# A change to a kernel

A Trainium2 kernel in Tile. Each change is traced through the code before it is run; then its result is given, and at the end why.

## The inputs

From the reference program:

~~~python
D_MODEL = 1024
BATCH = 1
SEQ = 512
DEPTH = 2
N_META = 16
N_MIXERS = 2
SB_HEADS = 16
SB_HEAD_DIM = D_MODEL // SB_HEADS
Q_BLOCK = 128
LRU_WIDTH = D_MODEL
LRU_BLOCKS = 8
LRU_BLOCK_DIM = LRU_WIDTH // LRU_BLOCKS
CONV_WIDTH = 4
LRU_C = 8.0
D_FF = 4 * D_MODEL
EPS = 1e-6
N_SB_LAYERS = (DEPTH + 1) // 2
N_LRU_LAYERS = DEPTH // 2
kernel_name = "hybrid_stickbreak_rglru_meta"
_drawn_inputs = setup_inputs
def setup_inputs(seed: int = 0) -> dict:
    key = jax.random.key(seed)
    ks = jax.random.split(key, 20)
    f32 = jnp.float32
    D = D_MODEL
    def nrm(k, shape, scale):
        return jax.random.normal(k, shape, f32) * scale
    a0 = jax.random.uniform(ks[11], (N_LRU_LAYERS, LRU_WIDTH), f32, 0.9, 0.999)
    return {
        "x": nrm(ks[0], (BATCH, SEQ, D), 1.0),
        "meta_tokens": nrm(ks[1], (N_META, D), 1.0),
        "norm_mix": 1.0 + nrm(ks[2], (DEPTH, D), 0.02),
        "norm_mlp": 1.0 + nrm(ks[3], (DEPTH, D), 0.02),
        "sb_w_qkv": nrm(ks[4], (N_SB_LAYERS, D, 3 * D), D ** -0.5),
        "sb_w_o": nrm(ks[5], (N_SB_LAYERS, D, D), D ** -0.5),
        "lru_w_in": nrm(ks[6], (N_LRU_LAYERS, D, 2 * LRU_WIDTH), D ** -0.5),
        "lru_conv_w": nrm(ks[7], (N_LRU_LAYERS, CONV_WIDTH, LRU_WIDTH), CONV_WIDTH ** -0.5),
        "lru_conv_b": nrm(ks[8], (N_LRU_LAYERS, LRU_WIDTH), 0.01),
        "lru_w_rg": nrm(ks[9], (N_LRU_LAYERS, LRU_BLOCKS, LRU_BLOCK_DIM, LRU_BLOCK_DIM), LRU_BLOCK_DIM ** -0.5),
        "lru_b_rg": nrm(ks[10], (N_LRU_LAYERS, LRU_WIDTH), 0.01),
        "lru_w_ig": nrm(ks[12], (N_LRU_LAYERS, LRU_BLOCKS, LRU_BLOCK_DIM, LRU_BLOCK_DIM), LRU_BLOCK_DIM ** -0.5),
        "lru_b_ig": nrm(ks[13], (N_LRU_LAYERS, LRU_WIDTH), 0.01),
        "lru_lambda": jnp.log(a0) - jnp.log1p(-a0),
        "lru_w_out": nrm(ks[14], (N_LRU_LAYERS, LRU_WIDTH, D), LRU_WIDTH ** -0.5),
        "mlp_w_up": nrm(ks[15], (DEPTH, D, D_FF), D ** -0.5),
        "mlp_w_down": nrm(ks[16], (DEPTH, D_FF, D), D_FF ** -0.5),
        "norm_final": 1.0 + nrm(ks[17], (D,), 0.02),
    }
def setup_inputs(seed=0):
    import zlib
    import numpy as np
    out = dict(_drawn_inputs(seed))
    spreads = {}
    factors = {'norm_mix': 3.06,
     'lru_conv_b': 26.629,
     'lru_b_rg': 149.399,
     'lru_b_ig': 78.94,
     'norm_final': 23.411,
     'norm_mlp': 4.435}
    for name, (base, spread) in spreads.items():
        noise = np.random.default_rng([zlib.crc32(name.encode()), seed]).standard_normal(out[name].shape)
        drawn = base * np.exp(spread * noise) if base else spread * noise
        out[name] = __import__('jax').numpy.asarray(drawn.astype(out[name].dtype))
    for name, factor in factors.items():
        out[name] = (out[name] * factor).astype(out[name].dtype)
    return out
~~~

## The kernel

This version passes the check below. Parts that the changes do not touch are left out, as marked.

~~~python
from contextlib import ExitStack
import concourse.bass as bass
import concourse.tile as tile
from concourse import mybir
from concourse._compat import with_exitstack
F32 = mybir.dt.float32
F32R = mybir.dt.float32r
AF = mybir.ActivationFunctionType
ALU = mybir.AluOpType
PSUM = bass.MemoryType.PSUM
P = 128
KC = 8
NM = 16
S = 512
T = NM + S
HT = T // 2
# ... lines 17 to 20 left out
ALL = ((0, HT), (HT, HT))
REAL = ((NM, S),)
(V_MIX0, V_MLP0, V_MIX1, V_MLP1, V_FIN) = range(0, 40, 8)
# ... lines 24 to 26 left out
HP = 400
W3, W2, W1, W0 = 304, 272, 400, 512
@with_exitstack
def tile_hybrid_trunk(ctx: ExitStack, tc: tile.TileContext, h0, vec, wqk, wv, wo, wob,
# ... lines 31 to 33 left out
    const = ctx.enter_context(tc.tile_pool(name="const", bufs=1))
    xsp = ctx.enter_context(tc.tile_pool(name="xsp", bufs=1))
    hsp = ctx.enter_context(tc.tile_pool(name="hsp", bufs=2))
    wp = ctx.enter_context(tc.tile_pool(name="wp", bufs=2))
    stp = ctx.enter_context(tc.tile_pool(name="stp", bufs=1))
    def f32(ap):
        return ap.bitcast(F32)
    def split(src, hi, lo, hi_eng=None, lo_eng=None):
        if hi_eng is None or hi_eng is act:
            act.activation(out=hi, in_=src, func=AF.Copy)
        else:
            hi_eng.tensor_copy(out=hi, in_=src)
        (lo_eng or dve).tensor_tensor(out=lo, in0=src, in1=f32(hi), op=ALU.subtract)
    runs = {"set": None, "before": [], "now": []}
    def after(ins, earlier):
        for i in earlier:
            tc.add_manual_dep(ins.ins, i.ins.name,
                              mybir.DependencyInfo(mybir.DependencyClass.NoSync, mybir.DependencyReason.DATA),
                              reason="table set order")
    def table(out, in_, func, tset, **kw):
        if runs["set"] != tset:
            runs["before"], runs["now"], runs["set"] = runs["now"], [], tset
            if tset == "natural_log_exp_and_others":
                pre = act.preload_act_table_set(tset)
                after(pre, runs["before"])
                runs["before"] = [pre]
        ins = act.activation(out=out, in_=in_, func=func, **kw)
        after(ins, runs["before"])
        runs["now"].append(ins)
        return ins
# ... lines 64 to 69 stand in the diff
        lo = wp.tile([P, KC * P], F32R, tag="wlo", name="wlo")
        split(raw[:, :n], hi[:, :n], lo[:, :n], hi_eng, lo_eng)
        return hi, lo
    def mm(o, lhsT, rhs, start, stop):
# ... lines 74 to 89 stand in the diff
    xl = [xsp.tile([P, T], F32R, name=f"xl{c}") for c in range(KC)]
    xs = {"h": xh, "l": xl}
    def xs_write(c, h_c, g0, c0=0):
        xh, xl = xs["h"], xs["l"]
        g = vecs[:, g0 + c:g0 + c + 1]
        act.activation(out=xh[c][:, c0:T], in_=h_c[:, c0:T], func=AF.Copy, scale=g)
        dve.scalar_tensor_tensor(out=xl[c][:, c0:T], in0=h_c[:, c0:T], scalar=g, in1=f32(xh[c][:, c0:T]),
                                 op0=ALU.mult, op1=ALU.subtract)
    ones = const.tile([P, P], F32, name="ones")
    dve.memset(ones, -1.0)
    eps = const.tile([P, 1], F32, name="eps")
    dve.memset(eps, EPS)
    class Norm:
        def __init__(self, c0=0):
            self.c0, self.first = c0, True
            self.acc = stp.tile([P, T], F32, tag="acc", name="acc")
        def add(self, c, h_c):
            c0 = self.c0
            if self.first:
                self.first = False
                act.activation(out=self.acc[:, c0:T], in_=h_c[:, c0:T], func=AF.Square)
            else:
                sq = stp.tile([P, T], F32, tag="sq", name="sq")
                act.activation(out=sq[:, c0:T], in_=h_c[:, c0:T], func=AF.Square)
                dve.tensor_tensor(out=self.acc[:, c0:T], in0=self.acc[:, c0:T], in1=sq[:, c0:T], op=ALU.add)
        def finish(self, ps, cols):
            rstd = stp.tile([P, T], F32, tag="rstd", name="rstd")
            for i, (c0, w) in enumerate(cols):
                pe.matmul(out=ps[i], lhsT=ones, rhs=self.acc[:, c0:c0 + w], start=True, stop=True)
                table(out=rstd[:, c0:c0 + w], in_=ps[i], func=AF.Sqrt, tset=SQRT, scale=-1.0 / (KC * P), bias=eps)
                dve.reciprocal(out=rstd[:, c0:c0 + w], in_=rstd[:, c0:c0 + w])
            return rstd
    cc = const.tile([P, 8], F32, name="cc")
    xs_mlp0 = []
    hs = [None, None]
    def h_chunk(c):
        return hs[c // 4][:, c % 4, :]
    def attention_layer():
        ap_ = ctx_a.enter_context(tc.tile_pool(name="attn", bufs=1))
        gps = ctx_a.enter_context(tc.tile_pool(name="gps", bufs=2, space=PSUM))
        zps = ctx_a.enter_context(tc.tile_pool(name="zps", bufs=4, space=PSUM))
        ops = ctx_a.enter_context(tc.tile_pool(name="ops", bufs=1, space=PSUM))
        def gtile():
            return gps.tile([P, S], F32, tag="g", name="g")
        def ztile():
            return zps.tile([P, S], F32, tag="z", name="z")
# ... lines 136 to 149 stand in the diff
            nrm.add(c, h_chunk(c))
        ident = ap_.tile([P, P], F32R, name="ident")
        ntri = ap_.tile([P, P], F32R, name="ntri")
        nones = ap_.tile([P, P], F32R, name="nones")
        m3 = ap_.tile([P, W3], F32R, name="m3")
        m2 = ap_.tile([P, W2], F32R, name="m2")
        m0 = ap_.tile([P, 256], F32R, name="m0")
        def aff(t, base, mult, step, op, fill):
            pool.affine_select(out=t, in_=t, pattern=[[step, t.shape[1]]], base=base,
                               channel_multiplier=mult, compare_op=op, fill=fill)
        scr = tmp("sp", 7)
        t_ = scr[:, 0:P]
        pool.memset(t_, 1.0)
        aff(t_, 0, 1, -1, ALU.is_equal, 0.0)
# ... lines 164 to 166 left out
        pool.tensor_copy(out=nones, in_=t_)
# ... lines 168 to 171 left out
        aff(t_, NM, -1, 1, ALU.is_gt, NEG)
        pool.tensor_copy(out=m0, in_=t_)
        scr = tmp("sp", 7)
        t_ = scr[:, 0:W2]
        pool.memset(t_, 0.0)
        aff(t_, 0, -1, 1, ALU.is_gt, NEG)
        pool.tensor_copy(out=m2, in_=t_)
        scr = tmp("sp", 7)
        pool.memset(scr[:, 0:W3], 0.0)
        aff(scr[:, 0:256], -112, -1, 1, ALU.is_gt, NEG)
        aff(scr[:, 256:272], 0, -1, 1, ALU.is_gt, NEG)
        aff(scr[:, 272:288], 112, -1, 1, ALU.is_gt, NEG)
        aff(scr[:, 272:288], -112, 1, 0, ALU.is_ge, NEG)
        pool.tensor_copy(out=m3, in_=scr[:, 0:W3])
        win0 = (0, 128, 256, 384, T - P)
        rstd8 = ap_.tile([P, T], F32, name="rstd8")
        rtok = ap_.tile([P, 5], F32, name="rtok")
# ... lines 189 to 205 stand in the diff
                gemm([g[:, 0:n]], [(c0, n)],
                     [(hi[:, k * P:(k + 1) * P], lo[:, k * P:(k + 1) * P], xh[k], xl[k]) for k in range(KC)])
                gs.append(g)
            return gs
        def qk_out(gs, scale):
            t = ap_.tile([P, T], F32, tag="qk32", name="qk32", bufs=2)
            for g, (c0, n) in zip(gs, ALL):
                with tc.high_priority(HP):
                    dve.tensor_tensor(out=t[:, c0:c0 + n], in0=g[:, 0:n], in1=scale[:, c0:c0 + n], op=ALU.mult)
            return t
        lo_h, hi_h = slice(0, 64), slice(64, 128)
        sides = ((lo_h, hi_h), (hi_h, lo_h))
        def put_q(t):
            q = vqp.tile([P, 2, 2, T], F32R, tag="q", name="q")
            for e, (own, oth) in enumerate(sides):
                act.activation(out=q[own, e, 0, :], in_=t[own, :], func=AF.Copy)
                dve.tensor_tensor(out=q[own, e, 1, :], in0=t[own, :], in1=f32(q[own, e, 0, :]), op=ALU.subtract)
                nc.sync.dma_start(out=f32(q[oth, e, :, :]), in_=f32(q[own, e, :, :]))
            return q
        def put_k(t):
            kk = ap_.tile([P, 2, T], F32R, tag="k", name="k", bufs=2)
            for e, (own, oth) in enumerate(sides):
                act.activation(out=kk[own, e, :], in_=t[own, :], func=AF.Copy)
                dve.tensor_tensor(out=kk[oth, e, :], in0=t[own, :], in1=f32(kk[own, e, :]), op=ALU.subtract)
            return kk
        def make_qk(p):
            t = qk_out(qk_mm(p, gtile), rstd8)
            with tc.high_priority(HP):
                q = put_q(t)
# ... lines 235 to 248 stand in the diff
            for k in range(KC):
                mm(pv, xh[k][:, t0:t0 + P], vhi[:, k, :], k == 0, False)
                mm(pv, xl[k][:, t0:t0 + P], vhi[:, k, :], False, False)
                mm(pv, xh[k][:, t0:t0 + P], vlo[:, k, :], False, k == KC - 1)
        def v_out(v2, pv, w):
            pv4 = pv.rearrange("p (a b d) -> p a b d", a=2, b=2)
            r = rtok[:, w:w + 1]
            for e in range(2):
                act.activation(out=v2[:, w, :, 3 * e, :], in_=pv4[:, :, e, :], func=AF.Copy, scale=r)
                dve.scalar_tensor_tensor(out=v2[:, w, :, 1 + e, :], in0=pv4[:, :, e, :], scalar=r,
                                         in1=f32(v2[:, w, :, 3 * e, :]), op0=ALU.mult, op1=ALU.subtract)
        def v2tile():
            return vqp.tile([P, 5, 2, 4, 64], F32R, tag="v2", name="v2")
        def make_v(g):
            with tc.high_priority(HP):
                vw = v_load(g)
            v2 = v2tile()
            for w in range(5):
                gt = gtile()
                v_mm(gt[:, 0:256], w, *vw)
                with tc.high_priority(HP):
                    v_out(v2, gt[:, 0:256], w)
            return v2
        def heads(p, q, kk, v2):
            po = [ops.tile([P, S], F32, tag=f"o{e}", name=f"o{e}") for e in range(2)]
            width = {3: 288, 2: W2, 1: W1, 0: S}
            z, sp, sh, sl = {}, {}, {}, {}
            def vst(w, e):
                return v2[:, w, p % 2, 2 * e:2 * e + 2, :]
            def z_mm(zt, e, t0, c, tok, w, start):
                ks = kk[:, e, t0:t0 + P]
                mm(zt[:, c:c + w], ks, q[:, e, 0, tok:tok + w], start, False)
                mm(zt[:, c:c + w], ks, q[:, e, 1, tok:tok + w], False, False)
            def do_z(t, e):
                zt = z[t, e] = ztile()
                if t == 3:
                    mm(zt[:, 0:W3], ident, m3, True, False)
                    z_mm(zt, e, 384, 0, 272, 256, False)
                    z_mm(zt, e, 0, 256, 0, 16, False)
                    z_mm(zt, e, T - P, 272, 512, 16, False)
                elif t == 2:
                    mm(zt[:, 0:W2], ident, m2, True, False)
                    z_mm(zt, e, 256, 0, 256, W2, False)
                elif t == 1:
                    z_mm(zt, e, 128, 0, 128, W1, True)
                    mm(zt[:, 0:256], ident, m2[:, 0:256], False, False)
                else:
                    z_mm(zt, e, 0, 0, NM, S, True)
                    mm(zt[:, 0:256], ident, m0, False, False)
            def two(src, w, htag, ltag, bufs, hi_eng, lo_eng):
                h_, l_ = tmp(htag, bufs, F32R), tmp(ltag, bufs, F32R)
                split(src[:, 0:w], h_[:, 0:w], l_[:, 0:w], hi_eng, lo_eng)
                return h_, l_
            def do_soft(t, e):
                w, zt = width[t], z[t, e]
                a = sp[t, e] = tmp("sp", 7)
                act.activation(out=a[:, 0:w], in_=zt[:, 0:w], func=AF.Abs)
                table(out=a[:, 0:w], in_=a[:, 0:w], func=AF.Exp, tset=LNEXP, scale=-1.0)
                table(out=a[:, 0:w], in_=a[:, 0:w], func=AF.Ln, tset=LNEXP, bias=1.0)
                dve.scalar_tensor_tensor(out=a[:, 0:w], in0=zt[:, 0:w], scalar=0.0, in1=a[:, 0:w],
                                         op0=ALU.max, op1=ALU.add)
                sh[t, e], sl[t, e] = two(a, w, "sh", "sl", 4, dve, dve)
            def do_s(t, e):
                w, zt = width[t], z[t, e]
# ... lines 313 to 324 stand in the diff
                else:
                    c = 128 if t == 1 else 112
                    wr = width[t + 1]
                    for x in two(sp[t + 1, e], wr, "rh", "rl", 2, dve, dve):
                        mm(zt[:, c:c + wr], nones, x[:, 0:wr], False, False)
                    if t == 1:
                        r = sp[1, e]
                        pool.tensor_tensor(out=r[:, 128:W1], in0=r[:, 128:W1], in1=sp[2, e][:, 0:W2], op=ALU.add)
            def do_o(t, e):
                w, zt = width[t], z[t, e]
                x = tmp("x", 2)
                table(out=x[:, 0:w], in_=zt[:, 0:w], func=AF.Exp, tset=LNEXP)
                ws = two(x, w, "wh", "wl", 2, act, pool)
                if t == 3:
                    for i, x in enumerate(ws):
                        mm(po[e][:, 256:512], vst(3, e), x[:, 0:256], i == 0, False)
                    for x in ws:
                        mm(po[e][:, 496:512], vst(4, e), x[:, 272:288], False, False)
                    for x in ws:
                        mm(zt[:, 288:304], vst(0, e), x[:, 256:272], False, False)
                    own, oth = sides[e]
                    m = ap_.tile([P, NM], F32, tag="om", name="om", bufs=2)
                    act.activation(out=m[own, :], in_=zt[oth, 288:304], func=AF.Copy)
                    dve.tensor_tensor(out=o[own, p, 0:NM], in0=zt[own, 288:304], in1=m[own, :], op=ALU.add)
# ... lines 349 to 361 left out
            for e, (own, oth) in enumerate(sides):
                m = tmp("x", 2)
                act.activation(out=m[own, :], in_=po[e][oth, :], func=AF.Copy)
                dve.tensor_tensor(out=o[own, p, NM:T], in0=po[e][own, :], in1=m[own, :], op=ALU.add)
        def decay():
            lam = vecs[:, V_LAM:V_LAM + 8]
            e1 = ap_.tile([P, 8], F32, name="e1")
            s1 = ap_.tile([P, 8], F32, name="s1")
            s2 = ap_.tile([P, 8], F32, name="s2")
            pl = ap_.tile([P, 8], F32, name="pl")
            act.activation(out=e1, in_=lam, func=AF.Abs)
            table(out=e1, in_=e1, func=AF.Exp, tset=LNEXP, scale=-1.0)
            dve.tensor_scalar_add(out=s1, in0=e1, scalar1=2.0)
            dve.reciprocal(out=s1, in_=s1)
            dve.tensor_tensor(out=s1, in0=s1, in1=e1, op=ALU.mult)
            dve.tensor_tensor(out=s2, in0=s1, in1=s1, op=ALU.mult)
            dve.memset(pl, 1.0 / 19.0)
            for j in range(17, 0, -2):
                dve.tensor_tensor(out=pl, in0=pl, in1=s2, op=ALU.mult)
                dve.tensor_scalar_add(out=pl, in0=pl, scalar1=1.0 / j)
            dve.tensor_tensor(out=pl, in0=pl, in1=s1, op=ALU.mult)
            dve.tensor_scalar(out=s2, in0=lam, scalar1=-1.0, scalar2=0.0, op0=ALU.mult, op1=ALU.max)
# ... lines 384 to 399 stand in the diff
        gt = gtile()
        v_mm(gt[:, 0:256], 4, *vw)
# ... lines 402 to 408 stand in the diff
                if p % 2 == 1:
                    v2 = make_v((p + 1) // 2)
# ... lines 411 to 422 stand in the diff
        def residual(m):
            xr = ap_.tile([P, T], F32, tag="qk32", name="xr", bufs=2)
            nc.sync.dma_start(out=xr, in_=h0[:, m, :])
            if m % 4 == 0:
# ... lines 427 to 435 stand in the diff
        x4 = [vqp.tile([P, 4, T], F32R, tag=t, name="x4") for t in ("v2", "v2", "q", "q")]
        xs_mlp0.append([x4[c // 4][:, c % 4, :] for c in range(KC)])
        xs_mlp0.append([x4[2 + c // 4][:, c % 4, :] for c in range(KC)])
        xs["h"], xs["l"] = xs_mlp0
# ... lines 440 to 450 stand in the diff
        c0a = cols[0][0]
        nb = len(cols)
        cw = cols[0][1]
        with ExitStack() as c2:
            hp = c2.enter_context(tc.tile_pool(name="hid", bufs=1))
# ... lines 456 to 464 stand in the diff
                for f in range(16):
                    hi, lo = load_unit(wup[l, 16 * half + f])
# ... lines 467 to 472 stand in the diff
                        dve.scalar_tensor_tensor(out=t3[:, i, :], in0=g[:, i, 0:cw], scalar=0.0, in1=r3[:, i, :],
                                                 op0=ALU.max, op1=ALU.mult)
                    r = hp.tile([P, T], F32, tag="r", name="r", bufs=2)
                    act.activation(out=hh[f][:, c0a:T], in_=t[:, c0a:T], func=AF.Square)
                    act.activation(out=r[:, c0a:T], in_=t[:, c0a:T], func=AF.Square)
                    dve.tensor_tensor(out=hl[f][:, c0a:T], in0=r[:, c0a:T], in1=f32(hh[f][:, c0a:T]),
                                      op=ALU.subtract)
                for m in range(KC):
                    us = [load_unit(wdn[l, half, m, j]) for j in range(2)]
                    g = gtile()
                    gemm([g[:, i, 0:w] for i, (_, w) in enumerate(cols)], cols,
                         [(us[k // 8][0][:, (k % 8) * P:(k % 8 + 1) * P], us[k // 8][1][:, (k % 8) * P:(k % 8 + 1) * P],
                           hh[k], hl[k]) for k in range(16)])
                    h3 = h_chunk(m)[:, c0a:T].rearrange("p (b w) -> p b w", b=nb)
                    dve.tensor_tensor(out=h3, in0=g[:, 0:nb, 0:cw], in1=h3, op=ALU.add)
                    if half == 1:
                        done(m, h_chunk(m))
    def mixer(nrm):
        with ExitStack() as c2:
            mp = c2.enter_context(tc.tile_pool(name="mix", bufs=1))
            gps = c2.enter_context(tc.tile_pool(name="xps", bufs=4, space=PSUM))
            def gtile():
                return gps.tile([P, 2, S], F32, tag="g", name="g")
            def gz(g):
                return [g[:, i, 0:HT] for i in range(2)]
            gw = []
            for src, nm in ((wrg, "rg"), (wig, "ig")):
                raw = wp.tile([P, KC * P], F32, tag="raw", name="raw", bufs=3)
                nc.sync.dma_start(out=raw, in_=src)
                hi = mp.tile([P, KC, P], F32R, name=f"{nm}h")
                lo = mp.tile([P, KC, P], F32R, name=f"{nm}l")
# ... lines 504 to 523 stand in the diff
                                  op0=ALU.mult, op1=ALU.add)
# ... lines 525 to 532 stand in the diff
                r = mp.tile([P, T], F32, tag=f"r{n}", name=f"r{n}")
                i_ = mp.tile([P, T], F32, tag=f"i{n}", name=f"i{n}")
                for (wh_, wl_), dst, vb in ((gw[0], r, V_BR), (gw[1], i_, V_BI)):
                    g = gtile()
                    gemm(gz(g), ALL, [(wh_[:, n, :], wl_[:, n, :], uh, ul)])
                    table(out=dst.rearrange("p (b w) -> p b w", b=2), in_=g[:, :, 0:HT], func=AF.Sigmoid,
                          tset=SIG, bias=vecs[:, vb + n:vb + n + 1])
# ... lines 540 to 552 stand in the diff
                c_ = cc[:, n:n + 1]
                table(out=th, in_=rs[n], func=AF.Tanh, tset=EXP, scale=c_)
                table(out=rs[n], in_=rs[n], func=AF.Exp, tset=EXP, scale=c_)
                ths.append(th)
            for n in range(KC):
                t = mp.tile([P, T], F32, tag="sq2", name="sq2", bufs=2)
                act.activation(out=t, in_=rs[n], func=AF.Square)
# ... lines 560 to 578 stand in the diff
                split(y, h_, l_)
                yh.append(h_)
                yl.append(l_)
            nrm2 = Norm(NM)
            for m in range(KC):
                hi, lo = load_unit(wout[m])
                g = gtile()
                gemm([g[:, 0, :]], ((0, S),),
                     [(hi[:, k * P:(k + 1) * P], lo[:, k * P:(k + 1) * P], yh[k], yl[k]) for k in range(KC)])
                hc = h_chunk(m)[:, NM:T]
                dve.tensor_tensor(out=hc, in0=g[:, 0, :], in1=hc, op=ALU.add)
                xs_write(m, h_chunk(m), V_MLP1, NM)
                nrm2.add(m, h_chunk(m))
        return nrm2
    with ExitStack() as ctx_v:
        vqp = ctx_v.enter_context(tc.tile_pool(name="vqp", bufs=2))
        with ExitStack() as ctx_a:
            nrm = attention_layer()
        nrm1 = Norm()
        def done0(c, h_c):
            xs_write(c, h_c, V_MIX1)
            nrm1.add(c, h_c)
# ... lines 601 to 617 stand in the diff
    def feat(a):
        return a.reshape(-1, P).T
    def units(w):
        k, m = w.shape
        return w.reshape(k // P, P, m // P, P).transpose(2, 1, 0, 3).reshape(m // P, P, k)
    h0 = np.concatenate([g["meta_tokens"], g["x"][0]], axis=0)
    h0 = h0.reshape(T, KC, P).transpose(2, 1, 0)
    nm, nl = g["norm_mix"], g["norm_mlp"]
    vec = np.concatenate(
# ... lines 627 to 639 stand in the diff
def build(arrays_in):
    import numpy as _np
    import concourse.bacc as _bacc
    import concourse.tile as _tile
    from concourse import mybir as _mybir
    nc = _bacc.Bacc("TRN2", target_bir_lowering=False, num_devices=1)
    arrays, args = {}, []
    for name, a in arrays_in.items():
        a = _np.ascontiguousarray(a)
        arrays[f"in_{name}_dram"] = a
        args.append(nc.dram_tensor(f"in_{name}_dram", a.shape, _mybir.dt.from_np(a.dtype), kind="ExternalInput").ap())
    args.append(nc.dram_tensor("out_0_dram", (P, KC, S), F32, kind="ExternalOutput").ap())
# ... lines 652 to 654 left out
def kernel(**inputs):
# ... lines 656 to 659 left out
    return o.transpose(2, 1, 0).reshape(1, S, KC * P)
~~~

## The check

Each version is built for the chip and then run in the instruction-level simulator with its race detector on. The run must end, and the outputs must be finite and agree with the reference within bounds. A version can fail by a data race, a semaphore race, a deadlock, NaN or inf, wrong values, a read of memory that it has not written, or a refusal by the build. The simulator fills memory that was never written with NaN and refuses most reads of bytes that still belong to an earlier tile. Tile gives a tile its slot at its first write; tiles of one tag take their slots in the order in which the code first writes them, while other ready work may be reordered; a deadlock over slots is found when the kernel is built.

## Change 1, to the kernel above

~~~diff
--- before.py
+++ after.py
@@ -64,6 +64,9 @@
     LNEXP, EXP, SIG, SQRT, GELU = ("natural_log_exp_and_others", "exp_and_others", "sigmoid_and_others",
                                    "sqrt_and_others", "gelu_apprx_tanh_and_others")
     def load_unit(src, lo_eng=None, hi_eng=None, n=KC * P):
+        with tc.high_priority(HP):
+            return load_unit_(src, lo_eng, hi_eng, n)
+    def load_unit_(src, lo_eng, hi_eng, n):
         raw = wp.tile([P, KC * P], F32, tag="raw", name="raw", bufs=3)
         nc.sync.dma_start(out=raw[:, :n], in_=src)
         hi = wp.tile([P, KC * P], F32R, tag="whi", name="whi")
@@ -74,16 +77,17 @@
         pe.matmul(out=o, lhsT=lhsT, rhs=rhs, start=start, stop=stop, skip_group_check=True)
     def gemm(outs, cols, ks, first=True, last=True):
         n = len(ks)
-        parts = [(i, j) for i in range(len(cols)) for j in range(n - 1)]
-        parts += [(i, n - 1) for i in range(len(cols))]
-        for i, j in parts:
+        ci = range(len(cols))
+        parts = [(i, j, "h") for i in ci for j in range(n - 1)] + [(i, j, "l") for i in ci for j in range(n - 1)]
+        parts += [(i, n - 1, x) for i in ci for x in "hl"]
+        for i, j, x in parts:
             whi, wlo, xhi, xlo = ks[j]
             c0, w = cols[i]
-            s = first and j == 0
-            e = last and j == n - 1
-            mm(outs[i], whi, xhi[:, c0:c0 + w], s, False)
-            mm(outs[i], whi, xlo[:, c0:c0 + w], False, False)
-            mm(outs[i], wlo, xhi[:, c0:c0 + w], False, e)
+            if x == "h":
+                mm(outs[i], whi, xhi[:, c0:c0 + w], first and j == 0, False)
+                mm(outs[i], whi, xlo[:, c0:c0 + w], False, False)
+            else:
+                mm(outs[i], wlo, xhi[:, c0:c0 + w], False, last and j == n - 1)
     vecs = const.tile([P, NV], F32, name="vecs")
     nc.sync.dma_start(out=vecs, in_=vec)
     xh = [xsp.tile([P, T], F32R, name=f"xh{c}") for c in range(KC)]
@@ -136,14 +140,14 @@
         def tmp(tag, bufs, dtype=F32):
             return ap_.tile([P, S], dtype, tag=tag, name=tag, bufs=bufs)
         raw = wp.tile([P, KC * P], F32, tag="raw", name="raw", bufs=3)
-        nc.sync.dma_start(out=raw, in_=wqk[0])
+        w_first = (wp.tile([P, KC * P], F32R, tag="whi", name="whi"), wp.tile([P, KC * P], F32R, tag="wlo", name="wlo"))
         for c in range(KC):
             if c % 4 == 0:
                 hs[c // 4] = hsp.tile([P, 4, T], F32, tag="hs", name="hs")
+                half = slice(c * P, (c + 4) * P)
+                nc.sync.dma_start(out=raw[:, half], in_=wqk[0][:, half])
+                split(raw[:, half], w_first[0][:, half], w_first[1][:, half])
             nc.sync.dma_start(out=h_chunk(c), in_=h0[:, c, :])
-        w_first = (wp.tile([P, KC * P], F32R, tag="whi", name="whi"), wp.tile([P, KC * P], F32R, tag="wlo", name="wlo"))
-        split(raw, *w_first)
-        for c in range(KC):
             xs_write(c, h_chunk(c), V_MIX0)
         nrm = Norm()
         for c in range(KC):
@@ -189,17 +193,16 @@
         st = {}
         def first_norm():
             po = [ops.tile([P, S], F32, tag=f"o{e}", name=f"o{e}") for e in range(2)]
+            pt = po[1][:, 300:305]
             for w, t0 in enumerate(win0):
-                pe.matmul(out=po[0][:, 300 + w:301 + w], lhsT=nrm.acc[:, t0:t0 + P], rhs=ones[:, 0:1],
-                          start=True, stop=True)
-            table(out=rtok, in_=po[0][:, 300:305], func=AF.Sqrt, tset=SQRT, scale=-1.0 / (KC * P), bias=eps)
+                pe.matmul(out=pt[:, w:w + 1], lhsT=nrm.acc[:, t0:t0 + P], rhs=ones[:, 0:1], start=True, stop=True)
+            table(out=rtok, in_=pt[:, 0:5], func=AF.Sqrt, tset=SQRT, scale=-1.0 / (KC * P), bias=eps)
             dve.reciprocal(out=rtok, in_=rtok)
             st["rstd"] = nrm.finish([t[:, 0:HT] for t in po], ALL)
             dve.tensor_scalar_mul(out=rstd8, in0=st["rstd"], scalar1=0.125)
         o = ap_.tile([P, KC, T], F32, name="o")
         def qk_mm(m, new, w=None):
-            with tc.high_priority(HP):
-                hi, lo = w or load_unit(wqk[m], lo_eng=pool)
+            hi, lo = w or load_unit(wqk[m], lo_eng=pool)
             gs = []
             for c0, n in ALL:
                 g = new()
@@ -235,14 +238,14 @@
             t = qk_out(qk_mm(KC + p, gtile), st["rstd"])
             with tc.high_priority(HP):
                 return q, put_k(t)
-        def v_load(g):
+        def v_load(g, lo_eng=None):
             vhi = hsp.tile([P, KC, 256], F32R, tag="hs", name="vhi")
             vlo = hsp.tile([P, KC, 256], F32R, tag="hs", name="vlo")
             for j in range(2):
                 raw = wp.tile([P, KC * P], F32, tag="raw", name="raw", bufs=3)
                 nc.sync.dma_start(out=raw, in_=wv[g, j])
                 r3 = raw.rearrange("p (k n) -> p k n", n=256)
-                split(r3, vhi[:, 4 * j:4 * j + 4, :], vlo[:, 4 * j:4 * j + 4, :], lo_eng=pool)
+                split(r3, vhi[:, 4 * j:4 * j + 4, :], vlo[:, 4 * j:4 * j + 4, :], lo_eng=lo_eng or pool)
             return vhi, vlo
         def v_mm(pv, w, vhi, vlo):
             t0 = win0[w]
@@ -313,12 +316,11 @@
                 for x in (sh[t, e], sl[t, e]):
                     mm(zt[:, 0:w], ntri, x[:, 0:w], False, False)
                 if t == 3:
-                    for x in (sh[t, e], sl[t, e]):
-                        mm(zt[:, 240:256], nones, x[:, 272:288], False, False)
+                    mm(zt[:, 240:256], ones, sp[t, e][:, 272:288], False, False)
                 elif t == 2:
                     for x in (sh[3, e], sl[3, e]):
                         mm(zt[:, 16:W2], nones, x[:, 0:256], False, False)
-                        mm(zt[:, 256:272], nones, x[:, 272:288], False, False)
+                    mm(zt[:, 256:272], ones, sp[3, e][:, 272:288], False, False)
                     r, r3 = sp[2, e], sp[3, e]
                     pool.tensor_tensor(out=r[:, 16:W2], in0=r[:, 16:W2], in1=r3[:, 0:256], op=ALU.add)
                     pool.tensor_tensor(out=r[:, 256:W2], in0=r[:, 256:W2], in1=r3[:, 272:288], op=ALU.add)
@@ -384,16 +386,18 @@
             dve.scalar_tensor_tensor(out=cc, in0=pl, scalar=2.0, in1=s2, op0=ALU.mult, op1=ALU.add)
             dve.tensor_scalar_mul(out=cc, in0=cc, scalar1=-8.0)
         gq = qk_mm(0, ztile, w_first)
-        gk = qk_mm(KC, ztile)
-        vw = v_load(0)
+        gk = qk_mm(KC, ztile, load_unit_(wqk[KC], pool, None, KC * P))
+        vw = v_load(0, dve)
         pvs = []
         for w in range(4):
             if w % 2 == 0:
                 gt = gtile()
             pvs.append(gt[:, 256 * (w % 2):256 * (w % 2) + 256])
             v_mm(pvs[w], w, *vw)
-        first_norm()
-        qk = (put_q(qk_out(gq, rstd8)), put_k(qk_out(gk, st["rstd"])))
+        with tc.high_priority(1000):
+            first_norm()
+        with tc.high_priority(HP):
+            qk = (put_q(qk_out(gq, rstd8)), put_k(qk_out(gk, st["rstd"])))
         v2 = v2tile()
         for w in range(4):
             v_out(v2, pvs[w], w)
@@ -402,7 +406,7 @@
         v_out(v2, gt[:, 0:256], 4)
         for p in range(KC):
             heads(p, *qk, v2)
-            if p == 0:
+            if p == 4:
                 decay()
             if p + 1 < KC:
                 qk = make_qk(p + 1)
@@ -411,12 +415,12 @@
         NA = 4
         def o_split(c):
             split(o[:, c, :], xh[c], xl[c])
-        for c in range(KC - 1):
-            o_split(c)
-        def proj(m, ks, res, w):
-            gs = []
+        with tc.high_priority(HP):
+            for c in range(KC - 2):
+                o_split(c)
+        def proj(m, ks, res, w, new=gtile):
             for c0, n in ALL:
-                g = gtile()
+                g = new()
                 gemm([g[:, 0:n]], [(c0, n)], [(w[0][:, j * P:(j + 1) * P], w[1][:, j * P:(j + 1) * P], xh[k], xl[k])
                                               for j, k in ks])
                 dve.tensor_tensor(out=h_chunk(m)[:, c0:c0 + n], in0=g[:, 0:n], in1=res[:, c0:c0 + n], op=ALU.add)
@@ -427,9 +431,14 @@
                 hs[m // 4] = hsp.tile([P, 4, T], F32, tag="hs", name="hs")
             return xr
         for m in range(NA):
-            proj(m, [(k, k) for k in range(7)], residual(m), load_unit(wo[m]))
+            proj(m, [(k, k) for k in range(6)], residual(m), load_unit(wo[m], lo_eng=pool))
+        o_split(6)
         o_split(7)
-        wl_ = load_unit(wob)
+        raw = wp.tile([P, KC * P], F32, tag="raw", name="raw", bufs=3)
+        nc.sync.dma_start(out=raw, in_=wob)
+        wl_ = [ap_.tile([P, 2, T], F32R, tag="k", name="wb", bufs=2).rearrange("p a t -> p (a t)")[:, 0:KC * P]
+               for _ in range(2)]
+        split(raw, *wl_)
         nrm = Norm()
         def fin(m):
             nrm.add(m, h_chunk(m))
@@ -440,11 +449,12 @@
         def final(m):
             xs_write(m, h_chunk(m), V_MLP0)
             nrm.add(m, h_chunk(m))
-        for m in range(NA):
-            proj(m, [(m, 7)], h_chunk(m), wl_)
+        for m in (4, 5, 0, 1, 6, 2, 3, 7):
+            if m < NA:
+                proj(m, [(2 * m, 6), (2 * m + 1, 7)], h_chunk(m), wl_)
+            else:
+                proj(m, [(k, k) for k in range(8)], residual(m), load_unit(wo[m], lo_eng=pool), ztile)
             final(m)
-            proj(m + NA, [(k, k) for k in range(8)], residual(m + NA), load_unit(wo[m + NA]))
-            final(m + NA)
         xs["h"], xs["l"] = xh, xl
         return nrm
     def mlp(l, cols, nrm, done, xh, xl):
@@ -456,9 +466,7 @@
             gps = c2.enter_context(tc.tile_pool(name="mps", bufs=4, space=PSUM))
             def gtile():
                 return gps.tile([P, 2, S], F32, tag="g", name="g")
-            g = gtile()
-            rstd = nrm.finish([g[:, i, 0:w] for i, (_, w) in enumerate(cols)], cols)
-            r3 = rstd[:, c0a:T].rearrange("p (b w) -> p b w", b=nb)
+            r3 = None
             hh = [hp.tile([P, T], F32R, name=f"hh{f}") for f in range(16)]
             hl = [hp.tile([P, T], F32R, name=f"hl{f}") for f in range(16)]
             for half in range(2):
@@ -467,6 +475,10 @@
                     g = gtile()
                     gemm([g[:, i, 0:w] for i, (_, w) in enumerate(cols)], cols,
                          [(hi[:, k * P:(k + 1) * P], lo[:, k * P:(k + 1) * P], xh[k], xl[k]) for k in range(KC)])
+                    if r3 is None:
+                        gs = gtile()
+                        rstd = nrm.finish([gs[:, i, 0:w] for i, (_, w) in enumerate(cols)], cols)
+                        r3 = rstd[:, c0a:T].rearrange("p (b w) -> p b w", b=nb)
                     t = hp.tile([P, T], F32, tag="t", name="t", bufs=2)
                     t3 = t[:, c0a:T].rearrange("p (b w) -> p b w", b=nb)
                     for i in range(nb):
@@ -504,20 +516,22 @@
                 r3 = raw.rearrange("p (k n) -> p k n", n=P)
                 split(r3, hi, lo)
                 gw.append((hi, lo))
-            g = gtile()
-            rstd = nrm.finish(gz(g), ALL)
-            r3 = rstd.rearrange("p (b w) -> p b w", b=2)
             rs, is_ = [], []
+            st = {}
             def rec_mm(n):
                 hi, lo = load_unit(win[KC + n])
                 g = gtile()
                 gemm(gz(g), ALL,
                      [(hi[:, k * P:(k + 1) * P], lo[:, k * P:(k + 1) * P], xh[k], xl[k]) for k in range(KC)])
+                if n == 0:
+                    gs = gtile()
+                    st["rstd"] = nrm.finish(gz(gs), ALL)
+                r3 = st["rstd"].rearrange("p (b w) -> p b w", b=2)
                 rec = mp.tile([P, 3 + T], F32, tag="rec", name="rec", bufs=2)
                 dve.memset(rec[:, 0:3], 0.0)
                 dve.tensor_tensor(out=rec[:, 3:].rearrange("p (b w) -> p b w", b=2), in0=g[:, :, 0:HT], in1=r3,
                                   op=ALU.mult)
-                u = mp.tile([P, T], F32, tag="u", name="u", bufs=3)
+                u = mp.tile([P, T], F32, tag="u", name="u", bufs=4)
                 def cw(j):
                     return vecs[:, V_CW + 8 * j + n:V_CW + 8 * j + n + 1]
                 dve.tensor_scalar(out=u, in0=rec[:, 0:T], scalar1=cw(0), scalar2=vecs[:, V_CB + n:V_CB + n + 1],
@@ -525,8 +539,8 @@
                 for j in range(1, 4):
                     dve.scalar_tensor_tensor(out=u, in0=rec[:, j:j + T], scalar=cw(j), in1=u,
                                              op0=ALU.mult, op1=ALU.add)
-                uh = mp.tile([P, T], F32R, tag="uh", name="uh", bufs=2)
-                ul = mp.tile([P, T], F32R, tag="ul", name="ul", bufs=2)
+                uh = mp.tile([P, T], F32R, tag="uh", name="uh", bufs=3)
+                ul = mp.tile([P, T], F32R, tag="ul", name="ul", bufs=3)
                 split(u, uh, ul)
                 return u, uh, ul
             def gates(n, u, uh, ul):
@@ -540,13 +554,22 @@
                 pool.tensor_tensor(out=i_, in0=i_, in1=u, op=ALU.mult)
                 rs.append(r)
                 is_.append(i_)
-            pend = None
+            pend = []
             for n in range(KC):
-                new = rec_mm(n)
-                if pend:
-                    gates(n - 1, *pend)
-                pend = new
-            gates(KC - 1, *pend)
+                pend.append(rec_mm(n))
+                if n >= 2:
+                    gates(n - 2, *pend[n - 2])
+            def gate_mm(m):
+                hi, lo = load_unit(win[m], lo_eng=pool)
+                g = gtile()
+                gemm([g[:, 0, :]], REAL,
+                     [(hi[:, k * P:(k + 1) * P], lo[:, k * P:(k + 1) * P], xh[k], xl[k]) for k in range(KC)])
+                gi = mp.tile([P, S], F32, tag="gi", name="gi", bufs=KC)
+                dve.tensor_tensor(out=gi, in0=g[:, 0, :], in1=st["rstd"][:, NM:T], op=ALU.mult)
+                return gi
+            gates(KC - 2, *pend[KC - 2])
+            gis = [gate_mm(0)]
+            gates(KC - 1, *pend[KC - 1])
             ths = []
             for n in range(KC):
                 th = mp.tile([P, T], F32, name=f"th{n}")
@@ -560,19 +583,16 @@
                 dve.scalar_tensor_tensor(out=ths[n], in0=t, scalar=1.0, in1=ths[n], op0=ALU.add, op1=ALU.mult)
             for n in range(KC):
                 table(out=ths[n], in_=ths[n], func=AF.Sqrt, tset=SQRT, scale=-1.0)
-                dve.tensor_tensor(out=is_[n], in0=ths[n], in1=is_[n], op=ALU.mult)
+                pool.tensor_tensor(out=is_[n], in0=ths[n], in1=is_[n], op=ALU.mult)
                 dve.tensor_tensor_scan(out=ths[n], data0=rs[n], data1=is_[n], initial=0.0,
                                        op0=ALU.mult, op1=ALU.add)
             yh, yl = [], []
             for m in range(KC):
-                hi, lo = load_unit(win[m])
-                g = gtile()
-                gemm([g[:, 0, :]], REAL,
-                     [(hi[:, k * P:(k + 1) * P], lo[:, k * P:(k + 1) * P], xh[k], xl[k]) for k in range(KC)])
-                gi = mp.tile([P, S], F32, tag="gi", name="gi", bufs=KC)
-                dve.tensor_tensor(out=gi, in0=g[:, 0, :], in1=rstd[:, NM:T], op=ALU.mult)
+                if m:
+                    gis.append(gate_mm(m))
+                gi = gis[m]
                 table(out=gi, in_=gi, func=AF.Gelu_apprx_tanh, tset=GELU)
-                y = mp.tile([P, S], F32, tag="u", name="y", bufs=3)
+                y = mp.tile([P, S], F32, tag="u", name="y", bufs=4)
                 dve.tensor_tensor(out=y, in0=gi, in1=ths[m][:, NM:T], op=ALU.mult)
                 h_ = mp.tile([P, S], F32R, tag=f"r{m}", name=f"yh{m}")
                 l_ = mp.tile([P, S], F32R, tag=f"i{m}", name=f"yl{m}")
@@ -601,17 +621,44 @@
         mlp(0, ALL, nrm, done0, *xs_mlp0)
     nrm = mixer(nrm1)
     nrm3 = Norm(NM)
-    mlp(1, REAL, nrm, nrm3.add, xh, xl)
     with ExitStack() as c2:
+        fin = c2.enter_context(tc.tile_pool(name="fin", bufs=1))
+        hg = [fin.tile([P, S], F32, name=f"hg{c}") for c in range(KC)]
+        identf = fin.tile([P, P], F32, name="identf")
+        pool.memset(identf, 1.0)
+        pool.affine_select(out=identf, in_=identf, pattern=[[-1, P]], base=0, channel_multiplier=1,
+                           compare_op=ALU.is_equal, fill=0.0)
+        sq7 = fin.tile([P, T], F32, name="sq7")
+        def done1(c, h_c):
+            if c < KC - 1:
+                nrm3.add(c, h_c)
+            else:
+                act.activation(out=sq7[:, NM:T], in_=h_c[:, NM:T], func=AF.Square)
+            act.activation(out=hg[c], in_=h_c[:, NM:T], func=AF.Copy, scale=vecs[:, V_FIN + c:V_FIN + c + 1])
+        mlp(1, REAL, nrm, done1, xh, xl)
         fps = c2.enter_context(tc.tile_pool(name="fps", bufs=1, space=PSUM))
-        fin = c2.enter_context(tc.tile_pool(name="fin", bufs=4))
+        pt = fps.tile([P, S], F32, name="pt")
         ps = fps.tile([P, S], F32, name="ps")
-        rstd = nrm3.finish([ps], REAL)
-        for c in range(KC):
-            y = fin.tile([P, S], F32, tag="y", name="y")
-            dve.scalar_tensor_tensor(out=y, in0=h_chunk(c)[:, NM:T], scalar=vecs[:, V_FIN + c:V_FIN + c + 1],
-                                     in1=rstd[:, NM:T], op0=ALU.mult, op1=ALU.mult)
-            nc.sync.dma_start(out=out[:, c, :], in_=y)
+        rt = fin.tile([P, 4], F32, name="rt")
+        dg = fin.tile([P, 4, P], F32, name="dg")
+        for i, a in enumerate((nrm3.acc, sq7)):
+            for w in range(4):
+                mm(pt[:, w:w + 1], a[:, NM + w * P:NM + (w + 1) * P], ones[:, 0:1], i == 0 and w == 0, i == 1)
+        table(out=rt, in_=pt[:, 0:4], func=AF.Sqrt, tset=SQRT, scale=-1.0 / (KC * P), bias=eps)
+        dve.reciprocal(out=rt, in_=rt)
+        for w in range(4):
+            dve.tensor_scalar(out=dg[:, w, :], in0=identf, scalar1=rt[:, w:w + 1], scalar2=-1.0,
+                              op0=ALU.mult, op1=ALU.mult)
+            pe.matmul(out=ps[:, w * P:(w + 1) * P], lhsT=ones, rhs=dg[:, w, :], start=(w == 0), stop=True,
+                      skip_group_check=True)
+        rb = fin.tile([P, S], F32, name="rb")
+        act.activation(out=rb, in_=ps, func=AF.Copy)
+        for c in (0, 5, 1, 2, 6, 3, 4, 7):
+            if c < 5:
+                dve.tensor_tensor(out=hg[c], in0=ps, in1=hg[c], op=ALU.mult)
+            else:
+                pool.tensor_tensor(out=hg[c], in0=rb, in1=hg[c], op=ALU.mult)
+            (nc.sync if c < 5 else act).dma_start(out=out[:, c, :], in_=hg[c])
 def _layout(inputs):
     import numpy as np
     g = {k: np.asarray(v) for k, v in inputs.items()}
@@ -627,13 +674,13 @@
         [feat(nm[0]), feat(nl[0]), feat(nm[1]), feat(nl[1]), feat(g["norm_final"])]
         + [feat(g["lru_conv_w"][0, j]) for j in range(4)]
         + [feat(g[n][0]) for n in ("lru_conv_b", "lru_b_rg", "lru_b_ig", "lru_lambda")], axis=1)
+    d = KC * P
     wqkv, wo = g["sb_w_qkv"][0], g["sb_w_o"][0]
-    d = KC * P
     wv = wqkv[:, 2 * d:].reshape(2, 4, P, 4, 256).transpose(3, 0, 2, 1, 4).reshape(4, 2, P, d)
     up, dn = g["mlp_w_up"], g["mlp_w_down"]
     wdn = dn.reshape(2, 2, 2, KC, P, KC, P).transpose(0, 1, 5, 2, 4, 3, 6).reshape(2, 2, KC, 2, P, d)
     return dict(
-        h0=h0, vec=vec, wqk=units(wqkv[:, :2 * d]), wv=wv, wo=units(wo), wob=wo[7 * P:],
+        h0=h0, vec=vec, wqk=units(wqkv[:, :2 * d]), wv=wv, wo=units(wo), wob=wo[6 * P:, :4 * P].reshape(2, P, 4, P).transpose(1, 2, 0, 3).reshape(P, d),
         win=units(g["lru_w_in"][0]),
         wrg=g["lru_w_rg"][0].transpose(1, 0, 2).reshape(P, d), wig=g["lru_w_ig"][0].transpose(1, 0, 2).reshape(P, d),
         wout=units(g["lru_w_out"][0]), wup=np.stack([units(up[0]), units(up[1])]), wdn=wdn)
~~~

### Trace

1. Hunks in order.
- `load_unit` wraps `load_unit_` in `high_priority(HP)`: tags raw (3), whi/wlo (2).
- `gemm` reorders parts into "h" and "l".
- First weight load goes by halves of `raw`, with the splits inside the h0 loop.
- `first_norm` puts statistics in `po[1][:, 300:305]`.
- `v_load` takes `lo_eng`.
- `do_s` replaces two F32R products by one F32 product with `ones` and `sp`.
- `decay` moves to p == 4.
- Projection: `NA` tiles over 6 chunks, then pairs (6, 7) from a repacked `wob`, whose split goes into tag "k"; the order is (4,5,0,1,6,2,3,7), some with `ztile`.
- `mlp` and `mixer` call `nrm.finish` after the first gemm.
- Mixer: u 4, uh/ul 3, gates lag two, `gate_mm(0)` early, multiply on pool.
- Tail: `fin` pool, hg, diagonal broadcast.
- `_layout` changes `wob`.

2. `gemm`, n=8, two cols. Start is carried by (i, 0, "h"), first for each output since the h parts of i come in j order. The end is (i, 7, "l"), emitted last. For n=1 (gates), parts are (0,0,h),(0,0,l),(1,0,h),(1,0,l): start on h, stop on l. For n=2 (`proj` over 6, 7), start on j=0 and stop on j=1. In gz the two outputs lie in separate banks: g is [P,2,512] fp32, 4 KiB. Sums are complete.

3. First load: `half = slice(c*P, (c+4)*P)` for c = 0 and 4 gives 0:512 and 512:1024. Both are loaded and split before `qk_mm(0, ztile, w_first)`. The merged loop still does `xs_write` on c after its own DMA.

4. `first_norm`: `pt = po[1][:, 300:305]`, five single matmuls with start=True in one bank. Each start clears bits, not data, and none accumulates, so data persist. Then `finish` writes `t[:, 0:HT]` = columns 0:264 of both banks; the sqrt read of 300:305 is disjoint from 0:264, and tracking by bank orders PE against ACT. Values hold. `nrm.acc` and `ones` are F32 on both sides.

5. Does the raised priority of 1000 or HP invert slot order? Tiles of one tag are first written in code order, so `gq`, `gk` (ztile, four of four), then gtiles for pvs (two of two) are fixed. `qk_out` frees z. `gt` for w=4 needs a g slot, freed by `v_out` of w 0 and 1, which precedes it in code. Does v2tile come from vqp, with q? Different tags. This closes by listing: every release precedes its claimant.

6. `load_unit_(wqk[KC], pool, None, KC*P)` passes lo_eng=pool, hi_eng=None (ACT). It is evaluated before the call, whi slot 2 of 2. `v_load(0, dve)`: `lo_eng or pool` gives dve. It allocates hs tags, two slots, after h tiles 0 and 1: those are read by `xs_write` and `nrm.add`, all earlier in code.

7. `do_s`, t == 3. Before: nones × (sh + sl) over 272:288. Now `ones` × `sp`. `ones` is -1.0 everywhere, and `nones` is a copy of `t_` from omitted lines; the role of a negative full matrix matches, since `ntri` subtracts from z and `rstd` uses scale -1/(KC·P). `sp` is F32, `ones` F32: legal. Is `sp[3,e]` 272:288 intact? `two(a, w...)` does not alter a; pool adds modify r = sp[2], not sp[3]. In t == 2, `mm(zt[:, 256:272], ones, sp[3,e][:, 272:288])` reads it before release; tag sp has 7 slots, and the later pool add at code end reads r3 too. An F32 matmul mixed with F32R in one accumulation bank: both write fp32 into PSUM, and flags are false/false.

8. Does `ones` exist when used? It is in `const`, bufs 1, written by memset. Yes.

9. `decay` at p == 4: writes `cc`, read in mixer. Its pool `ap_` is open through the loop, tags e1.. unchanged. It shares set LNEXP with heads.

10. `o_split` for 0..5, then xh/xl chunks overwritten with o; the last reads of xh are v and qk for p=7, earlier in code. With high priority, WAR edges from make_qk(7) and v group 3 still hold. o[:, c] for c ≤ 5 is ready before head 7 ends.

11. `proj` for m<4 with 6 chunks: `ks = [(k,k)]` for k 0..5, w from `load_unit(wo[m])`, where columns j·P are input block j. Result in `h_chunk(m)` plus residual. Then pairs: `[(2m, 6), (2m+1, 7)]`, m 0..3: j = 0..7, weights columns j·P. `wob = wo[6P:, :4P].reshape(2,P,4,P).transpose(1,2,0,3).reshape(P,d)`: axes (block k, row p, m, col) → (p, m, k, col); column = (2m+k)·P + col. Matches j = 2m for block 6, 2m+1 for 7. Shape 128×1024: 2·128·512 = 131072 = 128·1024. Good; the printed kernel reads `wob` through an AP, and the DMA target `raw` is [P,1024]. `build` takes shapes from the arrays.

12. Weights in tag "k": `[P,2,T]` = 1056 fp32 per partition, sliced to 1024; `rearrange("p a t -> p (a t)")` is contiguous. Same size as kk, two bufs, so no growth. Slots: kk of heads 6 and 7 must be released; their last reads come at heads(6) and heads(7), before in code. `wl_` is a list, indexed w[0], w[1]; all later users are the four pair projections. No further "k" allocation: no cycle. `split(raw, *wl_)` writes F32R via ACT and DVE; the matmul reads them.

13. Order (4,5,0,1,6,2,3,7): `residual(4)` allocates `hs[1]` when `m % 4 == 0` for m=4. `residual(0)` did hs[0]. m=5,6,7 use hs[1], already allocated. hs has 2 slots; the prior vhi/vlo of group 3 are read by make_v(3), earlier. In `proj(0..)` res is `h_chunk(m)`, in place on DVE with equal APs. `res[:, c0:c0+n]` matches. `final` then adds to nrm: order of summation only. `Norm.first` falls on c=4, writes acc. `gs=[]` removed; are gs returned after `proj`'s DVE line? The printed kernel shows `def residual` right after it, so nothing is returned. `ztile` has four slots free after heads.

14. `x4` tiles take v2 and q slots: `final` writes them via `xs["h"]` and `xs["l"]`. The q slots belonged to heads 6 and 7, v2 to groups 2 and 3, all read earlier. Also `nrm = Norm()` acc tag bufs=1: the old acc was read in `first_norm`.

15. `mlp`: `gs = gtile()` is the second of four two-bank slots, 8 banks. `r3` stays set in half 1. `rstd` tag has bufs 1; layer 0's `rstd` is last read in layer 0, mixer's `st["rstd"]` is last read by `gate_mm(7)`, before mlp(1). In mlp(0), `nrm1` is created before the call: acc tag bufs=1, created in code earlier but slotted at first write. `nrm1.add` first comes at half 1, after `finish` read of the old acc. `nrm3 = Norm(NM)` is created before mlp(1) likewise; `nrm` (nrm2) acc is read by finish at f=0 and `nrm3.add` first writes at half == 1.

16. Mixer: `pend[n-2]` for n=2..7 gives gates 0..5, then 6, 7. u lives for n, n-1, n-2: three alive while `rec_mm(n)` writes; uh/ul 3 slots; claimant n=3 needs slot 0, released by gates(0), which comes in code at n=2. u 4 as well. `y` shares tag u: size max T, later. `gate_mm(0)` allocates gi 0 of 8; all eight fit. Was `gates`' table Sigmoid followed by anything out of order? `gate_mm` has no table. `h_` tag r{m} is bufs 1: rs[m] is read by the scan before. `is_` likewise. The scan overwrites `ths[n]`; the pool multiply has SBUF operands only. Space grows by u T·4 = 2112 B plus uh, ul, 6336 B in all; the total is not formed here.

17. Tail space: `fin` is opened before mlp(1): hg 8·2048 = 16384, identf 512, sq7 2112, rt padded, dg 2048, rb 2048: about 23.2 KiB beside `hid`. Mlp sum: hid hh+hl 32·2112 = 67584, t and r 4·2112 = 8448; 76032. xsp 16·2112 = 33792; hsp 2·8448 = 16896; wp raw 3·4096 + whi, wlo 4·4096 = 28672; stp acc, sq, rstd 6336; const about 1 KiB. Sum about 163 KB + 23.2 KiB ≈ 187 KB, below about 208 KiB. In mlp(0) vqp adds q 2·8448 + v2 2·10240 = 37376, without fin: 200.4 KB, unchanged by this diff.

18. Tail values: `done1(7)` writes sq7 instead of acc. `pt[:, w]`: i=0, w=0 start clears the bank; w=1..3 flags false, bits clear, overwrite; i=1 accumulates. Columns are disjoint, all 128 partitions. The sum is -Σh² per token, scale -1/1024 gives the mean; sqrt, reciprocal. `dg = identf·rt·(-1)`, `ones.T @ dg` = +rt[token] on all partitions. Token w·128+j is at partition j of column w, and broadcast lands in column w·128+j. `start=(w==0)`, others overwrite clear bits. `done1` computes `hg` = h·g_fin after the final addition, since `done` is called at half == 1. The `mm` operands `a` and `ones` are F32. `pool` reads `rb` and `hg`, SBUF; DVE reads `ps`. PSUM pool `fps` opens after `mlp` released `mps`; two banks. `act.dma_start` is hardware-issued. DVE and ACT both read `ps` in one bank: tile-tracked, hence serialised.

19. Do the builder's pool rules bite? `fin` is pushed before hid and `fps` after it closes: stack order holds. In `attention_layer`, `fin(m)` is only a local function.

20. No fault found. The riskiest new access is the "k"-tag `wb` pair feeding `proj(m, [(2*m, 6), (2*m+1, 7)])`; the transpose in `wob=` closes its indexing, and the heads' earlier reads close its slots. A slot deadlock through raised priority and mixer space that is not totalled here remain as residual risk. The forecast is a pass.

Verdict before the run: it passes the check (chance of passing: 77 in 100).

### Result

The version passed the check.

## Why change 1 passed

A near version deadlocked:

~~~text
DeadlockException: Deadlock detected!
Tile g_425 (needed by I-426, InstMatmult from kernel.py::198) is waiting for a slot of tag 'g' (without tag= or offset=, a tile's tag is its name) of pool 'gps' (bufs=2); all of that tag's slots are held by g_325, g_374.
Tile whi_1142 (needed by I-1144, InstActivation from kernel.py::43) is waiting for a slot of tag 'whi' (without tag= or offset=, a tile's tag is its name) of pool 'wp' (bufs=2); all of that tag's slots are held by whi_760, whi_826.
[cut]
~~~

From that version to this one:

~~~diff
--- before.py
+++ after.py
@@ -194,5 +194,5 @@
         def first_norm():
             po = [ops.tile([P, S], F32, tag=f"o{e}", name=f"o{e}") for e in range(2)]
-            pt = gtile()
+            pt = po[1][:, 300:305]
             for w, t0 in enumerate(win0):
                 pe.matmul(out=pt[:, w:w + 1], lhsT=nrm.acc[:, t0:t0 + P], rhs=ones[:, 0:1], start=True, stop=True)
~~~

The place most easily broken is the two-slot tag `g` of pool `gps` around `first_norm()`. The `pvs` loop calls `gtile()` at w = 0 and w = 2, so both slots hold value products. They are freed only by `v_out(v2, pvs[w], w)`, which reads `rtok`. `rtok` comes from `table(out=rtok, in_=pt[:, 0:5], ...)`, so the statistics must not need a `g` slot themselves.

`pt = po[1][:, 300:305]` meets this by using the tile of tag `o1` from `ops`. `finish` later writes only columns 0:264 there (HT = 264), and the table read of 300:305 precedes it.

The near version had `pt = gtile()`, a third claim. Its message shows the wait: `g_425`, needed by I-426, a matmul, waits for tag 'g' (bufs=2) held by `g_325` and `g_374`. The holders are likely the two `pvs` tiles. I-426 comes from line 198, which by the hunk header is the statistics `pe.matmul` line. The message does not print the link back through `rtok`; that is in the code. The wait of `whi_1142` is likely a consequence; the cut message does not show its link.

The deciding rule is in the message and in the stated slot behaviour: a tile waits until a holder of its tag is released, and here the release depended on the waiter. The near version gave no program, so nothing reached a chip.

The trace in hindsight. The forecast was right. Steps 4 and 5 decided it: `pt` lies in `po[1]`, and the `g` slots are "two of two" for `pvs`. Neither states that `v_out` reads `rtok`, the link that would close a cycle if `pt` took a `g` slot, and step 20 names the `wb` tiles as the riskiest access instead.

Step 17 is false in "about 23.2 KiB": 16384 + 512 + 2112 + 2048 + 2048 = 23104 bytes, about 22.6 KiB before the small `rt`. The fit is unaffected.

Step 7 rested on left-out lines for the contents of `nones`. The pass settles the doubts of step 20 about slots under raised priority and about mixer space, for the build.

To carry over. When a scratch PSUM tile moves or is added between the filling of a tag's last slots and their release, check whether that release reads a value computed through the new tile; if so, take it from another tag, as `po[1]` does here.
